# A change to a kernel

A Trainium2 kernel in raw Bass. Each change is traced through the code before it is run; then its result is given, and at the end why.

## The inputs

From the reference program:

~~~python
D_MODEL = 2048
BATCH = 1
SEQ = 256
DEPTH = 1
N_DIFF_HEADS = 8
DIFF_QK_DIM = 64
DIFF_V_DIM = 2 * DIFF_QK_DIM
N_DSA_HEADS = 8
DSA_HEAD_DIM = 128
N_IDX_HEADS = 16
IDX_DIM = 64
INDEX_TOPK = 256
D_FF = ((8 * D_MODEL // 3 + 255) // 256) * 256
ROPE_THETA = 500000.0
ROPE_FRACTION = 4
Q_BLOCK = 128
ADA_CHUNKS = 6
RMS_EPS = 1e-6
DIFF_Q = N_DIFF_HEADS * 2 * DIFF_QK_DIM
DIFF_K = N_DIFF_HEADS * 2 * DIFF_QK_DIM
DIFF_V = N_DIFF_HEADS * DIFF_V_DIM
DSA_Q = N_DSA_HEADS * DSA_HEAD_DIM
DSA_K = DSA_HEAD_DIM
DSA_V = DSA_HEAD_DIM
IDX_Q = N_IDX_HEADS * IDX_DIM
IDX_K = IDX_DIM
IDX_W = N_IDX_HEADS
PROJ_SIZES = (DIFF_Q, DIFF_K, DIFF_V, DSA_Q, DSA_K, DSA_V, IDX_Q, IDX_K, IDX_W)
PROJ_TOTAL = sum(PROJ_SIZES)
MIX_WIDTH = DIFF_V + N_DSA_HEADS * DSA_HEAD_DIM
GRID_W = 64
N_META = 16
EPS = 1e-6
NEG_INF = -1e30
NA_HEADS = 8
NA_HEAD_DIM = 128
NA_WIN_ROWS = 8
NA_WIN_COLS = 16
NA_COL_BLOCK = 16
NA_KEY_COLS = NA_COL_BLOCK + NA_WIN_COLS
MLA_HEADS = 8
MLA_Q_RANK = 512
def setup_inputs(seed=0):
    out = dict(first_inputs(seed))
    for name, value in second_inputs(seed + 1).items():
        if name != "x":
            out[name + "_2"] = value
    return out
def setup_inputs(seed=0):
    import zlib
    import numpy as np
    out = dict(_drawn_inputs(seed))
    spreads = {}
    factors = {'g_ffn_post': 3.429,
     'lambda_q1': 8.0,
     'na_q_g_2': 3.783,
     'na_k_g_2': 3.006,
     'na_meta_bias_2': 11.905,
     'mla_cq_g_2': 4.405,
     'mla_q_g_2': 4.319,
     'mla_k_g_2': 4.763,
     'conv_b_2': 30.433,
     'na_rpb_2': 5.655,
     'na_out_g_2': 2.758,
     'mla_out_g_2': 2.79,
     'ffn_norm_g_2': 4.083}
    for name, (base, spread) in spreads.items():
        noise = np.random.default_rng([zlib.crc32(name.encode()), seed]).standard_normal(out[name].shape)
        drawn = base * np.exp(spread * noise) if base else spread * noise
        out[name] = __import__('jax').numpy.asarray(drawn.astype(out[name].dtype))
    for name, factor in factors.items():
        out[name] = (out[name] * factor).astype(out[name].dtype)
    return out
~~~

## The kernel

This version passes the check below. Parts that the changes do not touch are left out, as marked.

~~~python
import math
from collections import deque
from contextlib import ExitStack
import numpy as np
import concourse.bass as bass
from concourse import mybir
P = 128
F32 = mybir.dt.float32
F32R = mybir.dt.float32r
I32 = mybir.dt.int32
ALU = mybir.AluOpType
ACT = mybir.ActivationFunctionType
AX_X = mybir.AxisListType.X
T = 256
D = 2048
KD = D // P
FF = 5632
NM = 16
L = T + NM
# ... lines 20 to 31 left out
S_BANKS, S_BANK, T_BANK, O_BANK, M_BANK = (3, 4), 4, 5, 6, 7
# ... lines 33 to 94 left out
class Queues:
    ENGINES = ("sync", "scalar", "vector", "tensor", "gpsimd")
    def __init__(self, nc, ctx):
        self.nc, self.ctx = nc, ctx
        self.items = {e: [] for e in self.ENGINES}
        self.sems, self.count, self.owner = {}, {}, {}
# ... lines 101 to 110 left out
    def pe(self, fn, after=(), sig=None):
        return self.put("tensor", fn, after, sig, 1)
    def act(self, fn, after=(), sig=None):
        return self.put("scalar", fn, after, sig, 1)
    def dve(self, fn, after=(), sig=None):
        return self.put("vector", fn, after, sig, 1)
    def pool(self, fn, after=(), sig=None):
        return self.put("gpsimd", fn, after, sig, 1)
    def dma(self, out, src, after=(), sig=None):
# ... lines 120 to 139 left out
    def __init__(self, w, kts, cols, tiles, moving, n, evac, before=None, native=False, later=None, gap=2):
        self.w, self.kts, self.cols, self.tiles = w, kts, cols, tiles
        self.moving, self.n, self.evac, self.before = moving, n, evac, before
# ... lines 143 to 148 left out
def build(nc, io, out_dram):
    with ExitStack() as ctx:
# ... lines 151 to 164 left out
        R = Region(BASE)
        X = R.new("X", [P, KD, NQ2])
        AH = R.new("AH", [P, KD, L], F32R)
        MIX = alias("MIX", R.off, [P, KD, L])
        AL = R.new("AL", [P, KD, L], F32R)
# ... lines 170 to 180 left out
        rsA = R.new("rsA", [P, L])
        rsB = R.new("rsB", [P, L])
# ... lines 183 to 194 left out
        SQS = rb.new("SQS", [P, P + 2])
# ... lines 196 to 198 left out
        SQR = R.new("SQR", [P, 4, L])
# ... lines 200 to 206 left out
        ones = con0[:, P:2 * P]
        ps = [ctx.enter_context(nc.psum_tensor(f"ps{b}", [P, 512], F32)) for b in range(8)]
        free = [[] for _ in range(8)]
# ... lines 210 to 217 left out
        def mul(o, a, b, after=(), sig="dve_seq"):
            return dve(lambda e: e.tensor_tensor(o, a, b, ALU.mult), after, sig)
        def add(o, a, b, after=(), sig="dve_seq"):
            return dve(lambda e: e.tensor_tensor(o, a, b, ALU.add), after, sig)
        def sub(o, a, b, after=(), sig="dve_seq"):
            return dve(lambda e: e.tensor_tensor(o, a, b, ALU.subtract), after, sig)
        def vcopy(o, a, after=(), sig="dve_seq"):
            return dve(lambda e: e.tensor_copy(o, a), after, sig)
        def zero(o, after=(), sig="dve_seq"):
# ... lines 227 to 231 left out
        def stt(o, a, s, op0, b, op1, after=(), sig="dve_seq"):
            return dve(lambda e: e.scalar_tensor_tensor(out=o, in0=a, scalar=s, in1=b, op0=op0, op1=op1), after, sig)
        def add_max(o, a, b, mx, after=(), sig="dve_seq"):
            return dve(lambda e: e.tensor_tensor_reduce(out=o, in0=a, in1=b, scale=1.0, scalar=TAKEN, op0=ALU.add,
                                                        op1=ALU.max, accum_out=mx), after, sig)
        def recip(o, a, after=(), sig="dve_seq"):
            return dve(lambda e: e.reciprocal(o, a), after, sig)
        def acopy(o, a, after=(), sig="act_seq", scale=1.0):
            return act(lambda e: e.activation(o, a, ACT.Copy, scale=scale), after, sig)
        def afn(o, a, f, after=(), sig="act_seq", **kw):
            return act(lambda e: e.activation(o, a, f, **kw), after, sig)
        def mm(o, l, r, start=True, stop=True, after=(), sig=None, shared=False):
            return pe(lambda e: e.matmul(o, l, r, start=start, stop=stop, skip_group_check=shared), after, sig)
# ... lines 245 to 248 left out
        at = {"dma": 0, "conv": 0, "ada": 0, "mm": 0, "slot": 0, "hi": 0}
        ring = []
        user = [None] * len(slot_off)
        def place(c, release):
            c["slot"] = ring[at["slot"] % len(ring)]
# ... lines 254 to 256 left out
            if c["kind"] == "mm" and not c["group"].native:
# ... lines 258 to 265 left out
        def feed_conv(c):
# ... lines 267 to 272 left out
            k, w = c["k"], c["width"]
            r, h = raw[c["slot"]][:, 0:k, 0:w], whi[c["hi"]][:, 0:k, 0:w]
            t = acopy(h, r, [c["land"], c["hi_free"]], "w_hi")
# ... lines 276 to 280 left out
        def feed(n):
            feed_dmas(n + len(slot_off))
            while at["conv"] < len(plan) and at["conv"] <= n + 2 * AHEAD:
                if sum(c["kind"] == "mm" for c in plan[n + 1:at["conv"] + 1]) > AHEAD:
# ... lines 285 to 287 left out
        def plan_mm(group, i):
            kts = group.kts[i * CHUNK_K:(i + 1) * CHUNK_K]
            k = len(kts)
            at["mm"] += 1
# ... lines 292 to 295 left out
            place({"kind": "mm", "group": group, "kts": kts, "k": k, "src": src, "width": o, "first": i == 0,
                   "last": (i + 1) * CHUNK_K >= len(group.kts)}, ("mm_chunk", at["mm"]))
# ... lines 298 to 312 left out
        tok = {}
# ... lines 314 to 316 left out
        step = {"now": 0, "last": -9, "units": 0, "quarter": 0, "given": -9}
        m_busy = [False]
        evac_due = [False] * 8
        def spawn(gen, lane=None):
            if lane is None:
                lane = turn[0] % 2
                turn[0] += 1
            lanes[lane].append(gen(lane))
# ... lines 325 to 334 left out
        def pipe_step(gap):
            step["now"] += 1
# ... lines 337 to 340 left out
            if waiting and step["now"] - step["last"] >= gap and all(k in tok for k in waiting[0][0]):
                g = waiting.popleft()[1](step["units"])
                step["units"] += 1
                step["last"] = step["now"]
# ... lines 345 to 348 left out
        def pump():
            step["quarter"] += 1
            moved = [pipe_step(1)] + [lane_step(ln) for ln in range(3)]
            return any(moved) or step["quarter"] - step["given"] <= 2
# ... lines 353 to 355 left out
        def need(*keys):
            while any(k not in tok for k in keys):
                yield "wait"
# ... lines 359 to 361 left out
        def take_m():
            while m_busy[0] or evac_due[M_BANK] or step["quarter"] - step["given"] < 2:
                yield "wait"
            m_busy[0] = True
        def give_m(*after):
            free[M_BANK] = list(after)
            m_busy[0] = False
            step["given"] = step["quarter"]
        def side(quarter, gap):
            step["quarter"] += 1
# ... lines 372 to 377 left out
        def run_mm(c):
# ... lines 379 to 385 left out
            if c["last"]:
                order.sort(key=lambda o: (o[1], o[0]))
            bank_done, freed = {}, {}
            quarter = 0
            for j, (kk, i) in enumerate(order):
# ... lines 391 to 401 left out
                if g.native:
                    t = mm(o, raw[c["slot"]][:, kk, off:off + P], moving[0], start, last, hold, sig, True)
                else:
                    h = whi[c["hi"]][:, kk, off:off + P]
                    mm(o, h, moving[0], start, False, hold, None, True)
                    mm(o, h, moving[1], False, False, (), None, True)
                    t = mm(o, wlo[c["slot"]][:, kk, off:off + P], moving[0], False, last, (), sig, True)
# ... lines 409 to 430 left out
        def run_ada(c):
# ... lines 432 to 434 left out
            for kk in range(c["k"]):
# ... lines 436 to 441 left out
                else:
                    t = stt(a, w, csil[:, k:k + 1], ALU.mult, a, ALU.add, [c["land"], acc_last[acc_of(g)][k % 2]], sig)
                acc_last[acc_of(g)][k % 2] = t
            if k == KD - 1:
                a, b = acc[acc_of(g)]
                t = add(a[:, :], a[:, :], b[:, :], acc_last[acc_of(g)], "ada_acc")
                acc_due[acc_of(g)] = True
                (late_sums if g >= 20 else lanes[2]).append(column_sums(g, t))
        def column_sums(g, t):
            yield from take_m()
            for j in range(4):
                t1 = mm(ps[M_BANK][:, j * P:(j + 1) * P], acc[acc_of(g)][0][:, j * P:(j + 1) * P], ones, True, True,
# ... lines 454 to 456 left out
            tok["mod", g] = add(mod[:, 4 * g:4 * g + 4], ps[M_BANK][:, :].rearrange("p (j c) -> p j c", j=4)[:, :, 0],
# ... lines 458 to 461 left out
        def run(a, b):
            for n in range(a, b):
                feed(n)
                if plan[n]["kind"] == "mm":
                    run_mm(plan[n])
                elif n < stage_b:
                    step["quarter"] += 1
                    for ln in range(3):
                        lane_step(ln)
        def rsqrt_steps(dst, total, n, bufs, after, sig="rstd", addend=None, m=False, read=None):
            v, r, t = bufs
            if addend is None:
                tv = ts(v, total, 1.0 / n, ALU.mult, EPS, ALU.add, after, "rs_v")
            else:
                tv = stt(v, total, 1.0 / n, ALU.mult, addend, ALU.add, after, "rs_v")
            if m:
                give_m(tv)
            if read:
                read(tv)
            tl = afn(r, v, ACT.Ln, [tv])
            te = afn(r, r, ACT.Exp, [tl], "rs_e", scale=-0.5)
            yield
            a = mul(t, r, r, [te])
            b = stt(t, t, -0.5, ALU.mult, v, ALU.mult, [a])
            return stt(dst, t, 1.5, ALU.add, r, ALU.mult, [b], sig)
        def t3(w):
            return [tmp[:, j, 0:w] for j in range(3)]
        def sum_squares(src_of, ready_of, count, width, step, dst, n, key, also=()):
            def gen(lane):
# ... lines 491 to 504 stand in the diff
                    free[O_BANK] = [tv]
                tok[key] = yield from rsqrt_steps(dst, ps[O_BANK][:, 0:width], n, t3(width),
                                                  [ring[(count - 1) % 4]] + [tok[a] for a in also], read=read)
            return gen
        def ln_exp():
            act(lambda e: e.preload_act_table_set("natural_log_exp_and_others"))
        t_con1 = ("ld_con1", 16)
        t_vec = dma(vec[:, :], io["vecs"], [], "ld_vec")
        t_con0 = dma(con0[:, :], io["con0"], [], "ld_con0")
        R1 = Region(p_off)
        posi = alias("posi", p_off, [P, T], I32)
        OD = alias("OD", p_off, [P, 2, 8, P])
        IQ = R1.new("IQ", [P, 8, T])
        B2H = alias("B2H", R1.off, [P, 8, T], F32R)
        DQ = R1.new("DQ", [P, 8, T])
        B2L = alias("B2L", R1.off, [P, 8, T], F32R)
        DK = R1.new("DK", [P, 8, T])
        DV = R1.new("DV", [P, 2, 8, P])
        SQ = R1.new("SQ", [P, 8, T])
        SK = R1.new("SK", [P, T])
        SV = R1.new("SV", [P, 2, P])
        MI = R1.new("MI", [P, T])
        IKZ = R1.new("IKZ", [P, 2, T])
        SELB = R1.new("SELB", [P, 2, T])
        H = alias("H", R1.off, [P, KD, T])
        BH = R1.new("BH", [P, 8, T], F32R)
# ... lines 531 to 545 left out
        t_csil = afn(csil[:, :], vn("c", 0, 16), ACT.Silu, [t_vec], "csil")
# ... lines 547 to 549 left out
        def tables(lane):
# ... lines 551 to 558 left out
            for fi in range(2):
                t_ang = ts(ang, pf, con0[:, 256 + fi:257 + fi], ALU.mult, after=[tp, t_con0])
                for phase in (1, 0):
                    t = ts(turns, ang, 1.0 / two_pi, ALU.mult, 0.25 * phase, ALU.add, [t_ang])
                    t = ts(turns, turns, magic, ALU.add, after=[t])
                    t = ts(turns, turns, -magic, ALU.add, after=[t])
                    t = stt(rr, turns, -pa, ALU.mult, ang, ALU.add, [t, t_sin])
                    t = stt(rr, turns, -pb, ALU.mult, rr, ALU.add, [t])
                    t = stt(rr, turns, -pc, ALU.mult, rr, ALU.add, [t])
                    if phase:
                        t = ts(rr, rr, math.pi / 2, ALU.add, after=[t])
                    t = ts(rr, rr, 3.1415925, ALU.min, -3.1415925, ALU.max, [t], "angle")
                    t_sin = afn(rope1[:, 2 * fi + (1 - phase), :], rr, ACT.Sin, [t], "rope_tab")
# ... lines 572 to 574 left out
            t = mul(small[:, 2:4], vn("lambda_q", 0, 2), vn("lambda_k", 0, 2), [t_vec], "consts")
            yield from take_m()
            t = mm(ps[M_BANK][:, 0:2], ones, small[:, 2:4], after=[t, t_con0] + free[M_BANK], sig="lam_dot")
            t = afn(small[:, 4:6], ps[M_BANK][:, 0:2], ACT.Exp, [t], "lam_exp")
# ... lines 579 to 581 left out
            tok["nlam"] = ts(nlam, nlam, -LAM_INIT, ALU.add, after=[t], sig="consts")
            tok["gd"] = ts(gd, v1("g_diff_sub"), 1.0 - LAM_INIT, ALU.mult, after=[t_vec], sig="consts")
            tok["gq"] = ts(fold[:, 94:95], v1("na_q_g"), float(P) ** -0.5, ALU.mult, after=[t_vec], sig="consts")
        def ada_first(g):
            yield from need("rx", ("mod", g), ("mod", 4 + g))
            t = stt(fold[:, 4 * g:4 * g + 4], mod[:, 16 + 4 * g:20 + 4 * g], 1.0, ALU.add, vn("g_attn_pre", 4 * g, 4), ALU.mult,
                    [tok["mod", 4 + g]])
            for k in range(4 * g, 4 * g + 4):
                t1 = stt(H[:, k, :], X[:, k, 0:T], fold[:, k:k + 1], ALU.mult, rsA[:, 0:T], ALU.mult, [t, tok["rx"]], "xn")
                t1 = tok["h32", k] = afn(H[:, k, :], H[:, k, :], ACT.Identity, [t1, tok["mod", g]], "h32", bias=mod[:, k:k + 1])
                tok["h_hi", k] = acopy(AH[:, k, 0:T], H[:, k, :], [t1], "m_hi")
                yield
            for k in range(4 * g, 4 * g + 4):
                tok["h", k] = sub(AL[:, k, 0:T], H[:, k, :], AH[:, k, 0:T].bitcast(F32), [tok["h_hi", k]], "m_lo")
                yield
        def rope(dst, rot, cos, sin, key, t_raw):
            def gen(lane):
                w = wt[lane][0][:, :]
                yield from need("rope1")
                yield from take_m()
                t = mm(ps[M_BANK][:, 0:T], rot, dst, after=[t_raw, t_con1] + free[M_BANK], sig="rot")
                yield
                a = mul(w, ps[M_BANK][:, 0:T], sin, [t, tok["rope1"], tok.get(("wt", lane))])
                give_m(a)
                c = mul(dst, dst, cos, [t])
                tok["wt", lane] = tok[key] = add(dst, dst, w, [a, c], "roped")
            return gen
        def evac_rope(tile_of, rot, cos, sin, key, base):
            def evac(i, acc_, done):
                j = base + i
                t = acopy(tile_of(j), acc_[:, 0:T], [done], "proj")
                spawn(rope(tile_of(j), c1(rot), cos, sin, (key, j), t))
                return [t]
            return evac
        def to_tokens(src, dst, key, t_raw, slot):
            def gen(lane):
# ... lines 618 to 622 left out
                tok[key] = acopy(dst, ps[M_BANK][:, 0:2 * P].rearrange("p (k d) -> p k d", k=2), [t], "v_tok")
                give_m(tok[key])
                yield
            return gen
        def evac_v(base):
            def evac(i, acc_, done):
                wait_for(("dv", i) if base else "sv")
                t = acopy(VRAW[:, i, :], acc_[:, 0:T], [done, tok.get(("vraw", i))], "proj")
                spawn(to_tokens(VRAW[:, i, :], DV[:, :, base + i, :], ("dv", base + i), t, i))
                return [t]
            return evac
        def evac_misc(i, acc_, done):
            dst = [MI[:, :], SK[:, :], VRAW[:, 0, :]][i]
            t = acopy(dst, acc_[:, 0:T], [done], "proj")
            if i == 0:
                tok["mi"] = t
                spawn(index_keys, 0)
            elif i == 1:
                spawn(rope(dst, c1("rot128"), cos128, sin128, "sk", t), 1)
            else:
                spawn(to_tokens(dst, SV[:, :, :], "sv", t, 0), 1)
            return [t]
        iw = small[:, 16:48]
        def index_keys(lane):
# ... lines 647 to 649 left out
            yield from need("rope1")
            yield from take_m()
            t1 = mm(b[:, 0:T], c1("dup_ik"), MI[:, :], after=[tok["mi"], t_con1] + free[M_BANK], sig="ik_dup", shared=True)
            t1 = mm(b[:, T:2 * T], c1("dup_ik_rot"), MI[:, :], sig="ik_dup", shared=True)
            yield
            a = mul(w0[:, :], b[:, 0:T], cos64, [t1, tok["rope1"], tok.get(("wt", lane))])
            c = mul(w1[:, :], b[:, T:2 * T], sin64)
            give_m(c)
            for i in range(2):
                r = slice(64 * i, 64 * i + 64)
                t = add(IKZ[r, i, :], w0[r, :], w1[r, :], [a, c, tz], "ikz")
# ... lines 661 to 664 left out
            tok["iw"] = acopy(iw.rearrange("p (k h) -> p k h", k=2),
                              b[:, 0:2 * P].rearrange("p (k d) -> p k d", k=2)[:, :, 112:128], [t], "iw", scale=1.0 / 32.0)
            give_m(tok["iw"])
            yield
        def index_scores(lane):
            yield from need("iw", "ikz", *[("iq", j) for j in range(8)])
            relu = [we, ws]
            for qt in range(2):
# ... lines 673 to 675 left out
                made, read = {}, {}
                for j in range(10):
                    if j >= 2:
                        for i in range(2):
                            w = iw[:, qt * 16 + 2 * (j - 2) + i:qt * 16 + 2 * (j - 2) + i + 1]
                            r = relu[j % 2][:, i, 0:nk]
                            if j == 2 and i == 0:
                                t_sc = ts(cur, r, w, ALU.mult, after=[made[j - 2], tok["iw"], t_sc])
                            else:
                                t_sc = stt(cur, r, w, ALU.mult, cur, ALU.add, [made[j - 2], t_sc])
                        read[j - 2] = tok["relu", j % 2] = t_sc
                    if 1 <= j < 9:
                        b = S_BANKS[(j - 1) % 2]
                        made[j - 1] = afn(relu[(j - 1) % 2][:, :, 0:nk], ps[b][:, 0:2 * nk].rearrange("p (i k) -> p i k", i=2),
                                          ACT.Relu, [made[j - 1], tok.get(("relu", (j - 1) % 2))], "ix_relu")
                        free[b] = [made[j - 1]]
                    if j < 8:
                        b = S_BANKS[j % 2]
                        made[j] = mm(ps[b][:, 0:2 * nk].rearrange("p (i k) -> p i k", i=2), IQ[:, j, qt * P:(qt + 1) * P],
                                     IKZ[:, :, 0:nk], after=[tok["iq", j], tok["ikz"]] + free[b], sig="scores")
                    yield
                t_sc = add(cur[:, qt * P:nk], cur[:, qt * P:nk], c1("tri"), [t_sc, t_con1])
# ... lines 698 to 706 left out
                tok["selb", qt] = add(SELB[:, qt, qt * P:nk], SELB[:, qt, qt * P:nk], c1("tri"), [t], "selb")
# ... lines 708 to 710 left out
        def transposed(u, a, t, n):
# ... lines 712 to 715 left out
            t1 = acopy(pT[u % 2][:, 0:n, :], ps[T_BANK][:, 0:n * P].rearrange("p (k d) -> p k d", d=P),
# ... lines 717 to 720 left out
        def diff_unit(h, qt):
            def gen(u):
                nk = (qt + 1) * P
                bank = S_BANKS[u % 2]
                if qt == 0:
                    for i in range(2):
                        r = slice(64 * i, 64 * i + 64)
                        tok["kz", h] = acopy(kz[h % 2][r, i, :], DK[r, h, :], [tok["dk", h], t_kz[h % 2], tok.get(("kzf", h % 2))], "kz")
# ... lines 729 to 731 left out
                t = mm(s2, DQ[:, h, qt * P:(qt + 1) * P], kz[h % 2][:, :, 0:nk],
# ... lines 733 to 743 left out
                for i in range(2):
                    tok["ws"] = t2 = afn(e2[:, i, :], ws[:, i, 0:nk], ACT.Exp, [t1, tok.get("we")], "exps",
                                         bias=nm[:, i:i + 1], scale=0.125, accum_out=sm[:, i:i + 1])
                yield
                t = recip(rc, sm, [t2])
                t3_ = mul(rl, rc[:, 1:2], nlam, [t, tok["nlam"]])
                a = wa[u % 2][:, 0:nk]
                t = ts(a, e2[:, 0, :], rc[:, 0:1], ALU.mult, after=[t, tok.get(("wa", u % 2))])
                tok["we"] = t = stt(a, e2[:, 1, :], rl, ALU.mult, a, ALU.add, [t, t3_], "probs")
# ... lines 753 to 755 left out
                o = ps[O_BANK][:, 0:P]
                for k in range(qt + 1):
                    t2 = mm(o, pT[u % 2][:, k, :], DV[:, k, h, :], k == 0, k == qt, [t1, tok["dv", h]] + free[O_BANK], "weighed")
                tok["pT", u % 2] = t2
                yield
                t3_ = acopy(OD[:, qt, h, :], o, [t2, tok["selb", 1]], "diff_od")
                tok["od", h, qt] = afn(wq[:, :], o, ACT.Square, [t2], "diff_od", accum_out=small[:, 96 + 8 * qt + h:97 + 8 * qt + h])
                free[O_BANK] = [tok["od", h, qt]]
            return gen
        def diff_out(h0):
            def gen(lane):
                hs = range(h0, h0 + 4)
                yield from need(*[("od", h, qt) for h in hs for qt in range(2)])
# ... lines 769 to 772 left out
                for h in hs:
                    for qt in range(2):
                        i = 160 + 8 * qt + h
                        t1 = acopy(OD[:, qt, h, :], OD[:, qt, h, :], [t], "diff_on", scale=small[:, i:i + 1])
                    yield from take_m()
                    for qt in range(2):
                        t2 = tr(ps[M_BANK][:, qt * P:(qt + 1) * P], OD[:, qt, h, :], after=[t1] + free[M_BANK], sig="transposed")
                    t2 = acopy(BH[:, h, :], ps[M_BANK][:, 0:T], [t2, tok["gd"]], "bd_hi", scale=gd)
                    yield
                    tok["bd", h] = stt(BL[:, h, :], ps[M_BANK][:, 0:T], gd, ALU.mult, BH[:, h, :].bitcast(F32), ALU.subtract,
                                       [t2], "bd_lo")
                    give_m(tok["bd", h])
            return gen
        DSA_SCALE = float(P) ** -0.5
        def dsa_unit(h, qt):
            def gen(u):
# ... lines 789 to 791 left out
                t = mm(s, SQ[:, h, qt * P:(qt + 1) * P], SK[:, 0:nk], after=[tok["sq", h], tok["sk"]] + free[bank], sig="scores")
# ... lines 793 to 798 left out
                tok["ws"] = t2 = afn(we[:, 0, 0:nk], ws[:, 0, 0:nk], ACT.Exp, [t1, tok.get("we")], "exps", bias=nm,
                                     scale=DSA_SCALE, accum_out=sm)
                yield
                t = recip(rc, sm, [t2])
# ... lines 803 to 807 left out
                o = ps[O_BANK][:, 0:P]
                for k in range(qt + 1):
                    t2 = mm(o, SV[:, k, :], pT[u % 2][:, k, :], k == 0, k == qt, [t1, tok["sv"]] + free[O_BANK], "weighed")
                tok["pT", u % 2] = t2
                hi, lo = B2H[:, h, qt * P:(qt + 1) * P], B2L[:, h, qt * P:(qt + 1) * P]
                t3_ = acopy(hi, o, [t2], "b2_hi")
                yield
                tok["b2", h, qt] = sub(lo, o, hi.bitcast(F32), [t3_], "b2_lo")
                free[O_BANK] = [tok["b2", h, qt]]
            return gen
        w_in = tiled(io["w_in"])
        all_k = list(range(KD))
# ... lines 820 to 825 left out
        def from_h(k):
            wait_for(("h", k))
            return AH[:, k, 0:T], AL[:, k, 0:T], [tok["h", k]]
# ... lines 829 to 842 left out
        def sq_group(i):
            return w_in_group(3072 + 512 * i, evac_rope(lambda j: SQ[:, j, :], "rot128", cos128, sin128, "sq", 4 * i))
# ... lines 845 to 853 left out
        ring[:] = [*range(RAWS + HIS), END0]
        for g in range(4):
            for i in range(2 * KD // CHUNK_K):
# ... lines 857 to 862 left out
        ring[:] = [*range(RAWS + HIS), END0, IN_SQR]
        rest_ada = [(g, i) for g in range(8, 20) for i in range(KD // CHUNK_K)]
# ... lines 865 to 870 left out
        hook(late[0], lambda: spawn(index_scores, 0))
# ... lines 872 to 874 left out
        for h in range(8):
            for qt in range(2):
                unit([("sq", h), "sk", "sv", ("selb", 1)], dsa_unit(h, qt))
        hook(late[3], lambda: spawn(diff_out(0), 0))
        hook(late[6], lambda: spawn(diff_out(4), 0))
        for g in late:
            if not g.native:
                ring[:] = [*range(RAWS), END0, IN_SQR]
# ... lines 883 to 890 left out
        def evac_o1(c):
            def evac(i, acc_, done):
                tok["mix1", 4 * c + i] = acopy(MIX[:, 4 * c + i, 0:T], acc_[:, 0:T], [done], "mix1")
                return [tok["mix1", 4 * c + i]]
            return evac
        def evac_o2(c):
            def evac(i, acc_, done):
                n = 4 * c + i
                tok["mix", n] = add(MIX[:, n, 0:T], acc_[:, 0:T], MIX[:, n, 0:T], [done, tok["mix1", n]], "mix")
                return [tok["mix", n]]
            return evac
        def start_o2():
            spawn(sum_squares(lambda k: MIX[:, k, 0:T], lambda k: [("mix", k)], KD, T, 2, rsA[:, 0:T], D, "r_mix"), 1)
        for half in range(2):
            ring[:] = [*range(RAWS), END0] + ([] if half else [IN_SQR])
            for c in range(4):
                g = Group(w_o, list(range(8 * half, 8 * half + 8)), [(512 * c, 512 * c + 512)], two_banks(), from_b, T,
                          [evac_o1, evac_o2][half](c), start_o2 if half and c == 0 else None)
                plan_group(g, one_ada)
        while rest_ada:
            one_ada()
        user[END1] = plan[-1]["release"]
        ring[:] = [*range(RAWS), END0, END1]
        R2 = Region(p_off)
        CH = R2.new("CH", [P, 24, T], F32R)
        CL = R2.new("CL", [P, 24, T], F32R)
        FFB = R2.new("FFB", [P, KD, T])
        assert R2.off <= slot_off[RAWS + HIS + 1]
        r = Region(side_off)
        FU = r.new("FU", [P, 1, T])
        FA = r.new("FA", [P, 2, T])
        G = r.new("G", [P, 4, 260])
        SG = r.new("SG", [P, 4, T])
        CV = r.new("CV", [P, 2, T])
        MT = r.new("MT", [P, KD, NM])
        assert r.off <= side_off + SIDE
# ... lines 927 to 933 stand in the diff
            tg = stt(gsf, mod[:, 64:80], 1.0, ALU.add, vn("g_ffn_pre", 0, 16), ALU.mult)
# ... lines 935 to 948 stand in the diff
            expand_bias()
        def from_m1(k):
            wait_for(("m1", k))
            return AH[:, k, 0:NQ2], AL[:, k, 0:NQ2], [tok["m1", k]]
        def sc(i):
            return small[:, 176 + i:177 + i]
        def gate_unit1(i, acc_, done, bank):
            t = mul(G[:, i, 0:T], acc_[:, 0:T], rsB[:, 0:T], [done, tok["rs1"], tok.get(("sg", i))])
            u = vcopy(sc(i), acc_[:, T:T + 1], [tok.get(("sg", i))], "gate_t")
            evacuated(bank, u)
            yield
            tok["sg", i] = afn(SG[:, i, :], G[:, i, 0:T], ACT.Silu, [t, u, tok.get(("sgf", i))], "gate_s", bias=sc(i))
        def up_unit1(part, n0, w):
            def evac(i, acc_, done, bank):
                a = FA[:, i % 2, :]
                t = mul(FU[:, 0, :], acc_[:, 0:T], rsB[:, 0:T], [done])
                u = vcopy(sc(4 + i), acc_[:, T:T + 1])
                evacuated(bank, u)
                t = tok["sgf", i] = stt(a, FU[:, 0, :], sc(4 + i), ALU.add, SG[:, i, :], ALU.mult,
                                        [t, u, tok["sg", i], tok.get(("fa", i % 2))], "act32")
                yield from hidden_parts(part, w, n0 + i, a, t)
            return evac
        def hidden_parts(part, w, n, a, t):
            yield
            t = acopy(CH[:, n, :], a, [t, down_end[part]], "act_hi")
            yield
# ... lines 975 to 1000 left out
        def evac_down1(part, c):
            def evac(i, acc_, done):
                n = 4 * c + i
                if part == 0:
                    tok["ff1", n] = acopy(FFB[:, n, :], acc_[:, 0:T], [done], "ff1")
                    return [tok["ff1", n]]
                tok["ff", n] = add(FFB[:, n, :], acc_[:, 0:T], FFB[:, n, :], [done, tok["ff1", n]], "ff")
                return [tok["ff", n]]
            return evac
        rest_ada += [(g, i) for g in range(20, 24) for i in range(KD // CHUNK_K)]
        gm = vn("mix_norm_g", 0, 16)
        def meta_tokens(lane):
            mg = tmp[:, 0, 0:T].rearrange("p (k t) -> p k t", k=KD)
            sq = tmp[:, 1, 0:T].rearrange("p (k t) -> p k t", k=KD)
            t = mul(mg, MT[:, :, :], gm.unsqueeze(2).to_broadcast([P, KD, NM]), [tok["ld_meta"], t_vec])
            u = acopy(AH[:, :, T:L], mg, [t, ffn1_gu_end], "m_hi")
            t = afn(sq, MT[:, :, :], ACT.Square, [tok["ld_meta"]], "sq")
            yield
            tok["m2_meta"] = sub(AL[:, :, T:L], mg, AH[:, :, T:L].bitcast(F32), [u], "m_lo")
            t = dve(lambda e: e.reduce_sum(small[:, 184:200], sq.rearrange("p k t -> p t k"), AX_X), [t], "meta_sum")
            tok["meta"] = vcopy(X[:, :, T:NQ2], MT[:, :, 0:2], [tok["ld_meta"]], "meta")
            yield from take_m()
            t = mm(ps[M_BANK][:, 0:NM], ones, small[:, 184:200], after=[t] + free[M_BANK], sig="sq_sum")
            yield
            tok["rs2m"] = yield from rsqrt_steps(rsB[:, T:L], ps[M_BANK][:, 0:NM], D, [tmp[:, j, T:L] for j in range(3)], [t], m=True)
# ... lines 1026 to 1028 left out
        def ffn1_down2():
            gate_sums()
            ln_exp()
            spawn(meta_tokens, 1)
            spawn(sum_squares(lambda k: FFB[:, k, :], lambda k: [("ff", k)], KD, T, 2, rsA[:, 0:T], D, "r_ff", ["rs2m"]), 1)
        def some_ada(part):
            def between():
                if at["mm"] % 5 == 0 and len(rest_ada) > 16 * (1 - part):
                    one_ada()
            return between
        ffn1_gu_end = ffn(("w_gate", "w_up", "w_down"), from_m1, NQ2, from_m1, NQ2, lambda c: gate_unit1, up_unit1, evac_down1,
                          "rs1", start_ffn1, [gate_sums, ffn1_down2], some_ada)
# ... lines 1041 to 1055 left out
        CKH = rc_.new("CKH", [P, 2, L], F32R)
        CKL = rc_.new("CKL", [P, 2, L], F32R)
        assert rc_.off <= R3.off
        KA = R3.new("KA", [P, 8, L])
        VA = R3.new("VA", [P, 3, 8, P])
        rc_ = Region(kn_off)
        CQ = rc_.new("CQ", [P, 4, NQ2])
        CK = rc_.new("CK", [P, 2, L])
        assert rc_.off <= kn_off + size([P, 8, L])
        krz_off = R3.off
        KRZ = [R3.new(f"KRZ{i}", [P, L]) for i in range(2)]
        KR = R3.new("KR", [P, L])
        r = Region(side_off)
        E2 = r.new("E2", [P, L])
        S2 = r.new("S2", [P, L])
        A2 = [r.new(f"A2{i}", [P, L]) for i in range(2)]
        pT2 = [r.new(f"pT2{i}", [P, 3, 130]) for i in range(2)]
        SSB = r.new("SSB", [P, L])
        W = [[r.new(f"W{i}{j}", [P, L]) for j in range((5, 3)[i])] for i in range(2)] + [t3(L)]
        assert r.off <= side_off + SIDE, r.off - side_off
        def start_b2():
            wait_for("r_ff", *[("mod", g) for g in range(20, 24)])
            for h in range(8):
                for part in PARTS:
                    unit([("qr", h // 2), ("qn", h), ("kn", h), ("vb", h)], mla_unit(h, *part))
            for h in range(8):
# ... lines 1082 to 1099 stand in the diff
        def from_m2(n):
            def moving(k):
                wait_for(("m2", k))
                return AH[:, k, 0:n], AL[:, k, 0:n], [tok["m2", k]]
            return moving
        def evac_ckv(i, acc_, done):
            wait_for("rs2")
            if i == 2:
                tok["kpe"] = mul(KR[:, :], acc_[:, 0:L], rsB[:, :], [done, tok["rs2"], tok["x2", KD - 1]], "kpe")
                spawn(pe_keys, 1)
                return [tok["kpe"]]
            g = v1("mla_ckv_g", i)
            tok["ck32", i] = mul(CK[:, i, :], acc_[:, 0:L], rsB[:, :], [done, tok["rs2"], tok["rs2m"]], "ck32")
            t = acopy(CKH[:, i, :], CK[:, i, :], [tok["ck32", i]], "ck_hi", scale=g)
            tok["ck", i] = stt(CKL[:, i, :], CK[:, i, :], g, ALU.mult, CKH[:, i, :].bitcast(F32), ALU.subtract, [t], "ck_lo")
            if i == 1:
                spawn(sum_squares(lambda k: CK[:, k, :], lambda k: [("ck32", k)], 2, L, 2, RCK[:, :], 256, "rck", ["con2"]), 0)
            return [tok["ck32", i]]
        def evac_cq(i, acc_, done):
            g = v1("mla_cq_g", i)
            tok["cq32", i] = mul(CQ[:, i, :], acc_[:, 0:NQ2], rsB[:, 0:NQ2], [done], "cq32")
            t = acopy(CQH[:, i, :], CQ[:, i, :], [tok["cq32", i]], "cq_hi", scale=g)
            tok["cq", i] = stt(CQL[:, i, :], CQ[:, i, :], g, ALU.mult, CQH[:, i, :].bitcast(F32), ALU.subtract, [t], "cq_lo")
            if i == 3:
                spawn(sum_squares(lambda k: CQ[:, k, :], lambda k: [("cq32", k)], 4, NQ2, 2, rsA[:, 0:NQ2], 512, "rcq"), 0)
            return [tok["cq32", i]]
        def pe_keys(lane):
            m = ps[M_BANK][:, 0:L]
            s, y, z = W[lane][0][:, :], W[lane][1][:, :], W[lane][2][:, :]
            yield from need("zeros")
            t = afn(s, KR[:, :], ACT.Square, [tok["kpe"], tok.get(("w", lane))], "sq")
            u = ts(y, KR[:, :], v1("mla_k_rope_g"), ALU.mult, after=[tok["kpe"]], sig="pe_g")
            yield from take_m()
            t = mm(m, c2("half1"), s, after=[t, tok["con2"]] + free[M_BANK], sig="sq_sum")
            yield
            tok["kpev"] = ts(KPEV[:, :], m, 1.0 / 192, ALU.mult, EPS, ALU.add, [t], "kpev")
            give_m(tok["kpev"])
            yield from take_m()
            t = mm(m, c2("dup_pe"), y, after=[u] + free[M_BANK], sig="pe_dup")
            yield
            a = mul(z, m, c2("cos", L), [t])
            give_m(a)
            yield from take_m()
            t = mm(m, c2("dup_pe_rot"), y, after=free[M_BANK], sig="pe_dup")
            yield
            b = mul(s, m, c2("sin", L), [t])
            give_m(b)
            tok["w", lane] = tok["kr"] = add(KR[:, :], z, s, [a, b], "kr")
        def evac_qup(c):
            def evac(i, acc_, done):
                wait_for("rcq")
                dst = QN[:, 4 * c + i, :] if c < 2 else QR[:, i, :]
                key = ("qn32", 4 * c + i) if c < 2 else ("qr32", i)
                tok[key] = mul(dst, acc_[:, 0:NQ2], rsA[:, 0:NQ2], [done, tok["rcq"]], "qup")
                if c == 2:
                    spawn(mla_q(i), 0)
                return [tok[key]]
            return evac
        def evac_kvup(c):
            def evac(i, acc_, done):
                wait_for("rck")
                h = 4 * (c % 2) + i
                if c < 2:
                    wait_for("rcq")
                    tok["kn32", h] = mul(KN[:, h, :], acc_[:, 0:L], RCK[:, :], [done, tok["rck"]], "kvup")
                    spawn(mla_k(h), 2)
# ... lines 1166 to 1168 left out
                t = mul(SQR[:, i, :], acc_[:, 0:L], RCK[:, :], [done, tok["rck"], tok.get(("sqr", i)), tok.get(("v2", i))], "kvup")
                spawn(tokens2(SQR[:, i, :], VB, h, ("vb", h), t, i))
                if h == 7:
                    spawn(out_norm(rsA[:, 0:NQ2], "r_mla", [("bm", hh, 1) for hh in range(8)], SSA), 2)
                return [t]
            return evac
        def tokens2(src, dst, h, key, t_raw, slot):
            def gen(lane):
                b = ps[M_BANK]
                yield from need("zeros")
# ... lines 1179 to 1183 left out
                acopy(dst[:, 0:2, h, :], b[:, 0:2 * P].rearrange("p (k d) -> p k d", k=2), [t], None)
                tok[key] = acopy(dst[0:NM, 2, h, :], b[0:NM, 2 * P:3 * P], [tok["zeros"]], "v_tok")
                give_m(tok[key])
                yield
            return gen
        def mla_q(j):
            def gen(lane):
# ... lines 1191 to 1193 left out
                yield from need(("qr32", j), "kr")
                t_r = afn(x, QR[:, j, :], ACT.Square, [tok["qr32", j], tok.get(("w", lane))], "sq")
                rq = []
                for i, h in enumerate(hs):
                    t = afn(r, QN[:, h, :], ACT.Square, [tok["qn32", h], tok.get(("w", lane))] + rq, "sq")
                    yield from take_m()
                    mm(m, ones, r, True, False, [t] + free[M_BANK])
                    t = mm(m, c2(f"half{i}"), x, False, True, [t_r], "sq_sum")
# ... lines 1202 to 1205 left out
                    tok["qn", h] = stt(QN[:, h, :], QN[:, h, :], v1("mla_q_nope_g"), ALU.mult, w, ALU.mult, [t], "qn")
# ... lines 1207 to 1210 left out
                u = mm(m, c2("rot_mla"), y, after=[t] + free[M_BANK], sig="qr_rot")
                yield
                a = mul(v, m, c2("sin", NQ2), [u])
                give_m(a)
                b = mul(y, y, c2("cos", NQ2), [u])
                t = add(y, y, v, [a, b])
                for i in range(2):
                    rows = slice(64 * i, 64 * i + 64)
                    t1 = mul(QR[rows, j, :], QR[rows, j, :], (w0, w1)[i][rows, :], [t, rq[i]], "qr")
                tok["qr", j] = tok["w", lane] = t1
            return gen
        def mla_k(h):
            def gen(lane):
                m = ps[M_BANK][:, 0:L]
                v, r, w = [b[:, :] for b in W[lane][0:3]]
                yield from need("kr", "kpev", *([("mla_s", h - 2)] if h > 1 else []))
                t = afn(r, KN[:, h, :], ACT.Square, [tok["kn32", h], tok.get(("w", lane))], "sq")
                yield from take_m()
                t = mm(m, ones, r, after=[t] + free[M_BANK], sig="sq_sum")
# ... lines 1230 to 1232 left out
                mul(KRZ[h % 2][rows, :], KR[rows, :], w[rows, :], [t, tok["kr"], tok["zeros"], tok.get(("mla_s", h - 2))])
                tok["w", lane] = tok["kn", h] = stt(KN[:, h, :], KN[:, h, :], v1("mla_k_nope_g"), ALU.mult, w, ALU.mult, [t], "kn")
            return gen
        def softmax_e(u, rows, s, bias, scale, t):
# ... lines 1237 to 1239 left out
            if bias is None:
                t1 = dve(lambda e: e.tensor_tensor_reduce(out=src, in0=s, in1=ones[0:rows, 0:1].to_broadcast([rows, n]), scale=1.0,
# ... lines 1242 to 1246 left out
            t1 = ts(nm, mx, -scale, ALU.mult, after=[t1], sig="row_max")
            tok["fb", u % 2] = t1
            yield
            t2 = tok["s2"] = afn(E2[0:rows, 0:n], src, ACT.Exp, [t1, tok.get("e2")], "exps", bias=nm, scale=scale, accum_out=sm)
            yield
            rc = st(u, 3)[0:rows]
            t = recip(rc, sm, [t2])
# ... lines 1254 to 1257 left out
        def softmax_t(u, rows, b, c0, wide, t):
# ... lines 1259 to 1269 left out
            if wide:
                acopy(pT2[b][:, 0:2, cols], ps[T_BANK][:, 0:2 * rows].rearrange("p (k q) -> p k q", k=2), prev, None)
            t1 = acopy(pT2[b][0:NM, 2, cols], ps[T_BANK][0:NM, 2 * rows:3 * rows], prev, "pT_copy")
# ... lines 1273 to 1275 left out
        def weigh(h, qt, V, tv, BHI, BLO, SS, g, name, t, also):
            n = P + qt
            o = ps[O_BANK][:, 0:n]
            for k in range(3):
                t1 = mm(o, V[:, k, h, :], pT2[qt][:, k, 0:n], k == 0, k == 2, [t, tv] + free[O_BANK], "weighed")
            tok["pT2", qt] = t1
            hi, lo = BHI[:, h, qt * P:qt * P + n], BLO[:, h, qt * P:qt * P + n]
            t1 = acopy(hi, o, [t1] + also, "mix_hi", scale=g)
            t2 = afn(SQS[:, 0:n], o, ACT.Square, [tok.get("sqs")], "sq")
            yield
            t1 = stt(lo, o, g, ALU.mult, hi.bitcast(F32), ALU.subtract, [t2], "mix_lo")
            free[O_BANK] = [t1]
            ss = SS[:, qt * P:qt * P + n]
            tok["sqs"] = add(ss, ss, SQS[:, 0:n], [t2, tok["zeros"]], "mix_ss")
# ... lines 1290 to 1292 left out
        def mla_unit(h, c0, c1_, qt):
            def gen(u):
                j, rows = h // 2, c1_ - c0
                s = ps[S_BANK][0:rows, 0:L]
                mm(s, QN[:, h, c0:c1_], KN[:, h, :], True, False, [tok["kn", h], tok["qn", h], tok["qr", j]] + free[S_BANK])
                t = mm(s, QR[:, j, c0:c1_], KRZ[h % 2][:, :], False, True, [], "scores")
# ... lines 1299 to 1306 left out
        def out_norm(dst, key, heads, SS):
            def gen(lane):
                yield from need(*heads)
                m = ps[M_BANK][:, 0:NQ2]
                yield from take_m()
                t = mm(m, ones, SS[:, 0:NQ2], True, True, [tok["sqs"]] + free[M_BANK], "sq_sum")
                yield
                tok[key] = yield from rsqrt_steps(dst, m, 1024, t3(NQ2), [t], m=True)
            return gen
        def na_normed(dst, n, g, key, t_raw):
            def gen(lane):
                m = ps[M_BANK][:, 0:n]
                v, r, w = [b[:, 0:n] for b in W[lane][0:3]]
                t = afn(r, dst, ACT.Square, [t_raw, tok.get(("w", lane))], "sq")
                yield from take_m()
                t = mm(m, ones, r, after=[t] + free[M_BANK], sig="sq_sum")
                yield
                t = yield from rsqrt_steps(w, m, P, (v, r, w), [t], m=True)
                tok["w", lane] = tok[key] = stt(dst, dst, g, ALU.mult, w, ALU.mult, [t, tok["gq"]], "na_n")
            return gen
        def evac_ka(c):
            def evac(i, acc_, done):
                h = 4 * c + i
                t = mul(KA[:, h, :], acc_[:, 0:L], rsB[:, :], [done], "ka32")
                spawn(na_normed(KA[:, h, :], L, v1("na_k_g"), ("ka", h), t))
                return [t]
            return evac
        def evac_qa(c):
            def evac(i, acc_, done):
                h = 4 * c + i
                wait_for(("mla_s", h))
                t = mul(QA[:, h, :], acc_[:, 0:NQ2], rsB[:, 0:NQ2], [done, tok["mla_s", h]], "qa32")
                spawn(na_normed(QA[:, h, :], NQ2, fold[:, 94:95], ("qa", h), t))
                if h == 7:
                    spawn(out_norm(rsB[:, 0:NQ2], "r_na", [("bn", hh, 1) for hh in range(8)], SSB), 2)
                return [t]
            return evac
        def evac_va(c):
            def evac(i, acc_, done):
                h = 4 * c + i
                wait_for(("va", i) if c else ("vb", 4 + i))
                t = mul(SQR[:, i, :], acc_[:, 0:L], rsB[:, :], [done, tok["v2", i]], "va32")
                spawn(tokens2(SQR[:, i, :], VA, h, ("va", h), t, i))
# ... lines 1350 to 1352 left out
        def expand_bias():
            for qt in range(2):
                for r in range(2):
                    src = bass.AP(rpb.tensor, (7 - (2 * qt + r)) * 64 + 15, [[960, 8], [-1, 64], [1, T]])
                    dst = bias_dram[:, qt, 64 * r:64 * r + 64, :]
                    tok["bias_dram"] = q.put("gpsimd", lambda e, dst=dst, src=src: e.dma_start(dst, src),
                                             [tok["x1", KD - 1]], "st_bias", 16)
# ... lines 1360 to 1364 left out
        def na_unit(h, c0, c1_, qt):
            def gen(u):
# ... lines 1367 to 1370 left out
                if qt is not None:
                    v = fb[:, 0:T].rearrange("p (r c) -> p r c", r=4)
                    b_ = BIAS[h % 2][:, qt, :].rearrange("p (r c) -> p r c", r=4)
                    pool(lambda e: e.tensor_tensor(v, b_, c2("cols", 64).unsqueeze(1).to_broadcast([P, 4, 64]), ALU.add),
# ... lines 1375 to 1384 left out
                t = mm(s, QA[:, h, c0:c1_], KA[:, h, k0:L], after=[tok["qa", h], tok["ka", h]] + free[S_BANK], sig="scores")
# ... lines 1386 to 1394 left out
        ring[:] = range(RAWS)
# ... lines 1396 to 1422 left out
        def start_out2():
            pad("bn", BNH, BNL)
            spawn(sum_squares(lambda k: X[:, k, :], lambda k: [("x3", k)], KD, NQ2, 2, rsA[:, 0:NQ2], D, "rs3"), 1)
        g2 = vn("ffn_norm_g", 0, 16)
        def evac_out(half, c):
            def evac(i, acc_, done):
                n = 4 * c + i
                o = FO[:, i % 2, :]
                r, key = ((rsA, "r_mla"), (rsB, "r_na"))[half]
                wait_for(key)
                t = mul(o, acc_[:, 0:NQ2], r[:, 0:NQ2], [done, tok[key]], "out_t")
                u = add(X[:, n, :], X[:, n, :], o, [t], "x3")
                if half:
                    tok["x3", n] = u
                    u = acopy(AH[:, n, 0:NQ2], X[:, n, :], [u], "m_hi", scale=g2[:, n:n + 1])
                    tok["m3", n] = stt(AL[:, n, 0:NQ2], X[:, n, :], g2[:, n:n + 1], ALU.mult, AH[:, n, 0:NQ2].bitcast(F32),
                                       ALU.subtract, [u], "m_lo")
# ... lines 1440 to 1447 left out
        def from_m3(n):
            def moving(k):
                return AH[:, k, 0:n], AL[:, k, 0:n], [tok["m3", k]]
# ... lines 1451 to 1453 left out
        def start_ffn2():
            wait_for(("x3", KD - 1))
            tok["g_pad"] = zero(G[:, :, T + 1:T + 2], [tok["x3", KD - 1]], "cleared")
# ... lines 1457 to 1569 left out
~~~

## The check

Each version is built for the chip and then run in the instruction-level simulator with its race detector on. The run must end, and the outputs must be finite and agree with the reference within bounds. A version can fail by a data race, a semaphore race, a deadlock, NaN or inf, wrong values, a read of memory that it has not written, or a refusal by the build. The simulator fills memory that was never written with NaN and refuses most reads of bytes that still belong to an earlier tile.

## Change 1, to the kernel above

~~~diff
--- before.py
+++ after.py
@@ -491,14 +491,19 @@
                 while evac_due[O_BANK]:
                     yield "wait"
                 ring = [tok.get(("sqr", i)) for i in range(4)]
-                for k in range(count):
-                    yield from need(*ready_of(k))
-                    b = SQR[:, k % 4, 0:width]
-                    t = afn(b, src_of(k), ACT.Square, [tok[r] for r in ready_of(k)] + [ring[k % 4]], "sq")
-                    ring[k % 4] = mm(ps[O_BANK][:, 0:width], ones, b, k == 0, k == count - 1,
-                                     [t] + (free[O_BANK] if k == 0 else []), "sq_sum")
-                    tok["sqr", k % 4] = ring[k % 4]
-                    if k % step == step - 1 and k < count - 1:
+                made = {}
+                lag = min(step, 2)
+                for j in range(count + lag):
+                    if j < count:
+                        yield from need(*ready_of(j))
+                        made[j] = afn(SQR[:, j % 4, 0:width], src_of(j), ACT.Square,
+                                      [tok[r] for r in ready_of(j)] + [ring[j % 4]], "sq")
+                    k = j - lag
+                    if k >= 0:
+                        ring[k % 4] = mm(ps[O_BANK][:, 0:width], ones, SQR[:, k % 4, 0:width], k == 0, k == count - 1,
+                                         [made[k]] + (free[O_BANK] if k == 0 else []), "sq_sum")
+                        tok["sqr", k % 4] = ring[k % 4]
+                    if j % step == step - 1 and k < count - 1:
                         yield
                 yield from need(*also)
                 def read(tv):
@@ -927,7 +932,21 @@
         def start_ffn1():
             wait_for("r_mix", *[("mod", g) for g in range(8, 20)])
             spawn(x1_tiles, 0)
-            spawn(sum_squares(lambda k: X[:, k, 0:T], lambda k: [("x1", k)], KD, T, 2, rsB[:, 0:T], D, "rs1"), 1)
+            spawn(sum_squares(lambda k: X[:, k, 0:T], lambda k: [("x1", k)], KD, T, 1, rsB[:, 0:T], D, "rs1"), 1)
+        def residual_tiles(Y, width, rs, ga, gs, name, key, after):
+            t2 = None
+            for k in range(KD + 1):
+                if k < KD:
+                    y = Y[:, k, 0:width]
+                    t = mul(y, y, rs[:, 0:width], after)
+                if k:
+                    j = k - 1
+                    tok[key, j] = stt(AL[:, j, 0:T], X[:, j, 0:T], gs[:, j:j + 1], ALU.mult, AH[:, j, 0:T].bitcast(F32),
+                                      ALU.subtract, [t2], "m_lo")
+                if k < KD:
+                    tok[name, k] = stt(X[:, k, 0:T], y, ga[:, k:k + 1], ALU.mult, X[:, k, 0:T], ALU.add, [t], name)
+                    t2 = acopy(AH[:, k, 0:T], X[:, k, 0:T], [tok[name, k]], "m_hi", scale=gs[:, k:k + 1])
+                    yield
         def x1_tiles(lane):
             ga, gsf = fold[:, 16:32], fold[:, 32:48]
             ta = mul(ga, mod[:, 32:48], vn("g_attn_post", 0, 16), [tok["mod", g] for g in range(8, 20)])
@@ -935,14 +954,7 @@
             for j in (T, T + 1):
                 t = acopy(AH[:, :, j], mod[:, 48:64], [tok["mod", 15]], "m_hi")
                 sub(AL[:, :, j], mod[:, 48:64], AH[:, :, j].bitcast(F32), [t], "m_lo")
-            for k in range(KD):
-                t = mul(MIX[:, k, 0:T], MIX[:, k, 0:T], rsA[:, 0:T], [tok["r_mix"]])
-                tok["x1", k] = stt(X[:, k, 0:T], MIX[:, k, 0:T], ga[:, k:k + 1], ALU.mult, X[:, k, 0:T], ALU.add, [t, ta], "x1")
-                t = acopy(AH[:, k, 0:T], X[:, k, 0:T], [tok["x1", k], tg], "m_hi", scale=gsf[:, k:k + 1])
-                if k % 2:
-                    yield
-                tok["m1", k] = stt(AL[:, k, 0:T], X[:, k, 0:T], gsf[:, k:k + 1], ALU.mult, AH[:, k, 0:T].bitcast(F32),
-                                   ALU.subtract, [t], "m_lo")
+            yield from residual_tiles(MIX, T, rsA, ga, gsf, "x1", "m1", [tok["r_mix"], ta, tg])
             tok["ld_meta"] = dma(MT[:, :, :], io["metaT"], [], "ld_meta")
             tok["ld_mb"] = dma(MB[:, :, :], io["na_meta_bias"].partition_broadcast(P), [], "ld_mb")
             tok["con2"] = dma(con2[:, :], io["con2"], [tok["x1", KD - 1]], "ld_con2")
@@ -1082,18 +1094,11 @@
                 for part in PARTS:
                     unit([("qa", h), ("ka", h), ("va", h)], na_unit(h, *part))
             spawn(x2_tiles, 0)
-            spawn(sum_squares(lambda k: X[:, k, 0:T], lambda k: [("x2", k)], KD, T, 2, rsB[:, 0:T], D, "rs2"), 1)
+            spawn(sum_squares(lambda k: X[:, k, 0:T], lambda k: [("x2", k)], KD, T, 1, rsB[:, 0:T], D, "rs2"), 1)
         def x2_tiles(lane):
             gf = fold[:, 48:64]
             tg = mul(gf, mod[:, 80:96], vn("g_ffn_post", 0, 16), [tok["mod", g] for g in range(20, 24)])
-            for k in range(KD):
-                t = mul(FFB[:, k, :], FFB[:, k, :], rsA[:, 0:T], [tok["r_ff"]])
-                tok["x2", k] = stt(X[:, k, 0:T], FFB[:, k, :], gf[:, k:k + 1], ALU.mult, X[:, k, 0:T], ALU.add, [t, tg], "x2")
-                t = acopy(AH[:, k, 0:T], X[:, k, 0:T], [tok["x2", k], ffn1_gu_end], "m_hi", scale=gm[:, k:k + 1])
-                if k % 2:
-                    yield
-                tok["m2", k] = stt(AL[:, k, 0:T], X[:, k, 0:T], gm[:, k:k + 1], ALU.mult, AH[:, k, 0:T].bitcast(F32),
-                                   ALU.subtract, [t, tok["m2_meta"]], "m_lo")
+            yield from residual_tiles(FFB, T, rsA, gf, gm, "x2", "m2", [tok["r_ff"], tg, tok["m2_meta"]])
             last = [tok["x2", KD - 1]]
             for o in [pT2[0][:, :, :], pT2[1][:, :, :], KRZ[0][:, :], KRZ[1][:, :], SSA[:, :], SSB[:, :], VB[:, 2, :, :], VA[:, 2, :, :]]:
                 tok["zeros"] = pool(lambda e, o=o: e.memset(o, 0.0), last, "zeros")
~~~

### Trace

1. The diff in order.
- `sum_squares`: squares go out at index j and the ones-matmul at k = j - lag, with `lag = min(step, 2)`. It touches the four `SQR` slots, bank 6 (`O_BANK`), semaphores `sq` and `sq_sum`, and tokens `("sqr", i)`.
- `start_ffn1`: the rs1 sum has step 1 in place of 2.
- `residual_tiles`: a new shared generator over `Y`, `X`, `AH`, `AL`, with semaphores `x1`/`x2`, `m_hi`, `m_lo`.
- `x1_tiles`: its loop is replaced by that generator with `MIX`, `rsA`, `[tok["r_mix"], ta, tg]`.
- `start_b2`: rs2 gets step 1.
- `x2_tiles`: its loop is replaced with `FFB` and `[tok["r_ff"], tg, tok["m2_meta"]]`; `ffn1_gu_end` disappears.

2. Does the lagged loop cover every index? Take count 16, step 1, lag 1.
- j=0: square 0 into slot 0, k=-1, yield.
- j=1: square 1, matmul 0 with start true, yield.
- j=8: square 8 into slot 0, matmul 7 from slot 3.
- j=16: no square, matmul 15 with stop true; `k < count - 1` is false, so no yield.

With step 2, lag 2, j runs to 17. Yields come after odd j, and j=17 issues matmul 15. With count 2, matmuls 0 and 1 fall at j=2 and 3; with count 4, matmul 3 falls at j=5. Each matmul is issued once, in ascending order, with one start and one stop.

3. Can a square overwrite a slot whose matmul has not read it? Square j waits on `ring[j % 4]`. At j=4 with lag 2, matmuls 0 and 1 have already been issued (at j=2 and 3), so `ring[0]` is matmul 0. At j=15, matmul 11 was issued at j=13. The matmul itself waits `[made[k]]`, the square of that very index. With lag at most 2 and four slots, the entry is always the occupant's reader.

4. Another writer of `SQR` might see a stale `("sqr", i)`, because that token now moves only at the matmul. The printed outside writers are `evac_kvup` and `evac_va`. `evac_kvup` runs `wait_for("rck")` for every c and `wait_for("rcq")` when c < 2, and those keys appear only after the last matmul of each sum. rs2 is complete earlier, by `wait_for("rs2")` in `evac_ckv`. The pairs r_mix/rs1 and r_ff/rs2 share lane 1 and are also parted by `wait_for`; rck and rcq share lane 0. No second sum is open across the gap.

5. Bank 6 now gets its first matmul after a yield. `free[O_BANK]` is read at k == 0, when the matmul is issued, so the list is current. Could somebody claim the bank between the `evac_due[O_BANK]` test and then? The old body could also yield there inside `need`, and it held the bank open across yields. That alone proves nothing, so the users are checked.
- `diff_unit` and `dsa_unit` feed `w_o`, which precedes r_mix's inputs.
- `mla_unit` needs `qn`, whose evacuation waits for rcq, and `kn`, which waits for rck.
- `na_unit` needs later projections still.
- The FFN groups' banks are in omitted lines. For rs1, `from_m1` does `wait_for(("m1", k))`. `m1` 15 is issued in the lane 0 step that follows x1 15; `pump` steps all three lanes, so lane 1 issues matmul 15 in that same pump when the lanes keep level.
- rs3 with lag 2 ends one lane step later than before, and `start_ffn2` waits only for x3. The group schedule that would decide how close this is cannot be seen.

6. `residual_tiles` by hand.
- k=0: mul of y0, then x 0, then `t2` = acopy into `AH[0]`, yield.
- k=1: mul of y1; `AL[0]` is written under the old `t2`; x 1; a new `t2`; yield.
- k=8: mul of y8, `AL[7]`, x 8, `t2` for 8.
- k=16: only `AL[15]`, no yield.

`t2` is read before it is reassigned, so j and `t2` match. `tok[key, j]` is set for 0..15.

7. `MIX` is `alias("MIX", R.off, [P, KD, L])` made just before `AL = R.new(...)`, so `MIX[:, k]` and `AL[:, k]` are the same bytes. Does delaying `AL` by one trip, with the next mul ahead of it, destroy data? `AL[j]` with j = k-1 touches row k-1, while the mul ahead of it touches row k: disjoint. The last reader of `MIX[j]` is the x1 stt. `t2` waits for `tok[name, k]` of that row and `AL[j]` waits for `t2`, so the overwrite follows the read by semaphore. Columns T and T+1 of `AL`, written before the loop, lie outside `0:T`. The r_mix squares read `MIX` earlier, and every mul waits on `tok["r_mix"]`.

8. Dropped waits in x1. The stt used to wait `ta` and the acopy `tg`. Now each mul waits `ta` and `tg`, the stt waits `[t]`, and the acopy waits the stt. The Trainium skill's page on VectorE says its pipeline drain does not make a same-engine read-after-write safe without a semaphore. Here each link is a semaphore wait: `tg`, mul, `t`, stt, `tok[name, k]`, acopy. The scale read `gs[:, k:k + 1]` on ScalarE and the `ga` read are both behind it.

9. Dropped `ffn1_gu_end` in x2 looks the most dangerous: the acopy overwrites `AH[:, k, 0:T]`, which FFN1's gate and up matmuls read. The replacement is `tok["m2_meta"]`. In `meta_tokens`, `u = acopy(AH[:, :, T:L], mg, [t, ffn1_gu_end], "m_hi")`, then `tok["m2_meta"] = sub(..., [u], "m_lo")`. So m2_meta completes after u, and u after the gate/up end. Every x2 mul waits m2_meta, so stt, acopy and the `AL` write all follow it.

Does the name exist when it is looked up? `start_b2` first runs `wait_for("r_ff", ...)`, and that sum has `["rs2m"]` in `also`; rs2m is set at the end of `meta_tokens`, past m2_meta. No KeyError.

10. Consumers. `from_m1` and `from_m2` hold on the `m_lo` token, issued on VectorE in row order, and each one follows the `AH` copy of its row. The extra-column subs signal no printed sem besides `m_lo`, earlier in the count. `last = [tok["x2", KD - 1]]` and `kpe` still find that token, and the `con2` load finds `tok["x1", KD - 1]`. `FFB` has no readers after the x2 stt among the printed lines.

11. A cycle of waits? Every token named in the changed code is of an instruction already put on a queue when its waiter is put, so the new waits all point back in the order of issue. On the generator side, lane 1 needs `("x1", k)`, which lane 0 produces without waiting for lane 1.

12. Operands: in-place SBUF tensor ops and `[P, 1]` scalars, as VectorE and ScalarE allow; no new memory, and `made` is Python only.

13. Weighing. No fault was found. The riskiest new access is the x2 acopy into `AH` without `ffn1_gu_end`, closed by `u = acopy(..., [t, ffn1_gu_end], "m_hi")` behind `m2_meta`. The remainder is bank 6 against the unseen FFN schedule, where a race or wrong sums would show. The forecast is a pass.

Verdict before the run: it passes the check (chance of passing: 88 in 100).

### Result

The version passed the check.

## Why change 1 passed

A near version failed with a data race:

~~~text
RaceCondition: Single-core race (core 0)
WRITE(SQR_87) without proper synchronization with prior op READ(SQR_87) which is PE instruction #1, but this WRITE is only synchronized with PE instructions through #0.
Prior Instruction I-12656 :  PE Matmult wait:S[sq]>=1 out=[dt.float32@ps6_set:[[512, 128], [1, 256]]] in=[dt.float32@SQR_87_set:[[1088, 128], [1, 256]], dt.float32@con0_62_set+128:[[258, 128], [1, 128]]] start_tensor_calc=True stop_tensor_calc=False tile_size=(128, 128) tile_position=(0, 0)  update:S[sq_sum]++1
[cut]
~~~

From that version to this one:

~~~diff
--- before.py
+++ after.py
@@ -493,10 +493,11 @@
                 ring = [tok.get(("sqr", i)) for i in range(4)]
                 made = {}
-                for j in range(count + step):
+                lag = min(step, 2)
+                for j in range(count + lag):
                     if j < count:
                         yield from need(*ready_of(j))
                         made[j] = afn(SQR[:, j % 4, 0:width], src_of(j), ACT.Square,
                                       [tok[r] for r in ready_of(j)] + [ring[j % 4]], "sq")
-                    k = j - step
+                    k = j - lag
                     if k >= 0:
                         ring[k % 4] = mm(ps[O_BANK][:, 0:width], ones, SQR[:, k % 4, 0:width], k == 0, k == count - 1,
~~~

The place that could most easily break is reuse of the four `SQR` slots. Square j overwrites slot `j % 4`, and its only wait for that slot's reader is on `ring[j % 4]`, which is set when the matmul is issued. So matmul j - 4 must be issued before square j. With `lag = min(step, 2)`, matmul j - 4 goes out at trip j - 2 or j - 3, before square j at every step size.

The near version used `step` as the lag. At step 4 or more, trip j = 4 issues square 4 into slot 0 before `ring[0]` holds matmul 0, so the wait carries an old token or none. The message fits. The prior read is a matmul into `ps6` from `SQR_87` and `con0` with `start_tensor_calc=True stop_tensor_calc=False`, the first of a sum, and the write is ordered only through PE instruction #0.

Every printed call has step 1 or 2, where both versions act alike, so the failing call is in left-out lines. It is likely the sum behind `rx`, given `wait:S[sq]>=1` and width 256; the printed part of the message does not name the writer. The deciding rule comes from the code and the message: where a slot's overwrite takes its wait from a stored token, as square j does from `ring[j % 4]`, the slot's reader must already have set that token.

In x2, the dropped `ffn1_gu_end` is still reached through `tok["m2_meta"]`.

On a chip. No chip run of this version is shown, and a pass in the simulator leaves that open.

The trace in hindsight. The forecast was right. Step 3 decided it: "With lag at most 2 and four slots" states a sufficient bound (a lag of 3 would also do), and the near version had no bound.

Step 2 ran only steps 1 and 2 and did not ask what a larger step, in an unprinted call, would do; the `min` covers it. Step 4 listed the printed outside writers of `SQR` but passed over the printed ring entry `IN_SQR`, whose definition and guard are left out. Step 5 rested partly on the unseen FFN bank schedule; the pass settles that doubt, and the slot one, for the simulator only.

To carry over. When a producer is moved ahead of its consumer over a ring of slots, check that the consumer of the slot's previous occupant is issued, and its token stored, before the overwrite reads that token, for every lag that a call can pass.
